# A change to a kernel

A Trainium2 kernel in Tile. Each change is traced through the code before it is run; then its result is given, and at the end why.

## The inputs

From the reference program:

~~~python
D_MODEL = 2048
BATCH = 1
SEQ = 512
DEPTH = 1
N_MIXERS = 2
N_HEADS = 16
HEAD_DIM = 128
N_KV_GROUPS = 4
HEADS_PER_GROUP = N_HEADS // N_KV_GROUPS
CMP_BLOCK = 32
CMP_STRIDE = 16
CMP_HIDDEN = 2 * HEAD_DIM
SEL_BLOCK = 64
SEL_TOPK = 16
WINDOW = 512
Q_BLOCK = 128
N_GATES = 3
KV_WIDTH = N_KV_GROUPS * HEAD_DIM
NSA_IN_COLS = N_HEADS * HEAD_DIM + 6 * KV_WIDTH + N_GATES * N_HEADS
REL_BUCKETS = 32
REL_MAX_DIST = 128
SSM_GROUP = 16
SSM_GROUPS = D_MODEL // SSM_GROUP
SSM_STATE = 64
D_FF = ((8 * D_MODEL + 2) // 3 + 255) // 256 * 256
N_NSA_LAYERS = (DEPTH + N_MIXERS - 1) // N_MIXERS
N_S5_LAYERS = DEPTH // N_MIXERS
RMS_EPS = 1e-6
NEG_INF = -1e30
FORCE_SCORE = 1e9
kernel_name = "nsa_s5_interleaved_hybrid"
_drawn_inputs = setup_inputs
def setup_inputs(seed: int = 0) -> dict:
    key = jax.random.key(seed)
    ks = jax.random.split(key, 32)
    def nrm(k, shape, scale):
        return jax.random.normal(k, shape, jnp.float32) * scale
    D, H, DH, G, N, C = D_MODEL, N_HEADS, HEAD_DIM, SSM_GROUPS, SSM_STATE, SSM_GROUP
    n_idx = jnp.arange(N, dtype=jnp.float32)
    return {
        "x": nrm(ks[0], (BATCH, SEQ, D), 1.0),
        "rel_bias": nrm(ks[1], (REL_BUCKETS, H), 0.2),
        "mix_norm_g": 1.0 + nrm(ks[2], (DEPTH, D), 0.02),
        "ffn_norm_g": 1.0 + nrm(ks[3], (DEPTH, D), 0.02),
        "final_norm_g": 1.0 + nrm(ks[4], (D,), 0.02),
        "nsa_w_in": nrm(ks[5], (N_NSA_LAYERS, D, NSA_IN_COLS), D ** -0.5),
        "nsa_w_out": nrm(ks[6], (N_NSA_LAYERS, H * DH, D), (H * DH) ** -0.5),
        "cmp_pos_k": nrm(ks[7], (N_NSA_LAYERS, CMP_BLOCK, DH), 0.1),
        "cmp_w1_k": nrm(ks[8], (N_NSA_LAYERS, CMP_BLOCK * DH, CMP_HIDDEN), (CMP_BLOCK * DH) ** -0.5),
        "cmp_w2_k": nrm(ks[9], (N_NSA_LAYERS, CMP_HIDDEN, DH), CMP_HIDDEN ** -0.5),
        "cmp_pos_v": nrm(ks[10], (N_NSA_LAYERS, CMP_BLOCK, DH), 0.1),
        "cmp_w1_v": nrm(ks[11], (N_NSA_LAYERS, CMP_BLOCK * DH, CMP_HIDDEN), (CMP_BLOCK * DH) ** -0.5),
        "cmp_w2_v": nrm(ks[12], (N_NSA_LAYERS, CMP_HIDDEN, DH), CMP_HIDDEN ** -0.5),
        "s5_A_re": -0.5 + nrm(ks[13], (N_S5_LAYERS, G, N), 0.01),
        "s5_A_im": math.pi * n_idx + nrm(ks[14], (N_S5_LAYERS, G, N), 0.01),
        "s5_log_dt": jax.random.uniform(ks[15], (N_S5_LAYERS, G), jnp.float32,
                                        math.log(1e-3), math.log(1e-1)),
        "s5_B_re": nrm(ks[16], (N_S5_LAYERS, G, N, C), (2 * C) ** -0.5),
        "s5_B_im": nrm(ks[17], (N_S5_LAYERS, G, N, C), (2 * C) ** -0.5),
        "s5_C_re": nrm(ks[18], (N_S5_LAYERS, G, C, N), (2 * N) ** -0.5),
        "s5_C_im": nrm(ks[19], (N_S5_LAYERS, G, C, N), (2 * N) ** -0.5),
        "s5_D": nrm(ks[20], (N_S5_LAYERS, D), 1.0),
        "s5_w_glu": nrm(ks[21], (N_S5_LAYERS, D, 2 * D), D ** -0.5),
        "ffn_w_in": nrm(ks[22], (DEPTH, D, 2 * D_FF), D ** -0.5),
        "ffn_w_out": nrm(ks[23], (DEPTH, D_FF, D), D_FF ** -0.5),
    }
def setup_inputs(seed=0):
    import zlib
    import numpy as np
    out = dict(_drawn_inputs(seed))
    spreads = {}
    factors = {'mix_norm_g': 8.0,
     'ffn_norm_g': 4.072,
     'final_norm_g': 8.207,
     'cmp_pos_k': 8.0,
     'cmp_pos_v': 8.0}
    for name, (base, spread) in spreads.items():
        noise = np.random.default_rng([zlib.crc32(name.encode()), seed]).standard_normal(out[name].shape)
        drawn = base * np.exp(spread * noise) if base else spread * noise
        out[name] = __import__('jax').numpy.asarray(drawn.astype(out[name].dtype))
    for name, factor in factors.items():
        out[name] = (out[name] * factor).astype(out[name].dtype)
    return out
~~~

## The kernel

This version passes the check below. Parts that the changes do not touch are left out, as marked.

~~~python
import math
from contextlib import ExitStack
import numpy as np
import concourse.bass as bass
import concourse.tile as tile
from concourse import mybir
from concourse._compat import with_exitstack
from concourse.masks import make_identity
F32 = mybir.dt.float32
F32R = mybir.dt.float32r
I32 = mybir.dt.int32
AF = mybir.ActivationFunctionType
OP = mybir.AluOpType
AX = mybir.AxisListType
PSUM = bass.MemoryType.PSUM
DRAM = bass.MemoryType.DRAM
S, D, H, DH, G, HPG = 512, 2048, 16, 128, 4, 4
NT, KC = S // 128, D // 128
WIN, DFF = 5168, 5632
NCMP, NB, MAXD = 31, 32, 128
EPS, NEG, SCALE = 1e-6, -1e30, DH ** -0.5
UL, CL = 640, 62
C_KC, C_VC, C_KS, C_VS, C_KW, C_VW, C_GL = (2048 + 512 * i for i in range(7))
RAW, CONV = 3, 4
N_SPILL = 4
NF = DFF // 128
N_PLAIN = 3
N_TAIL = 4
KEPT = (3, 8, 13, 17, 19)
SEVEN = [KEPT + x for x in ((5, 10, 15), (5, 10, 15, 0, 1, 2, 4)) + 2 * ((5, 10, 15, 0, 1, 2, 4, 6, 7),)]
ORDER = [tuple(range(22)),
         (3, 6, 5, 7, 0, 9, 8, 11, 10, 12, 1, 14, 13, 16, 2, 17, 15, 18, 4, 19, 20, 21),
         (5, 9, 3, 10, 11, 6, 12, 15, 8, 14, 0, 16, 13, 1, 18, 7, 17, 2, 19, 4, 20, 21),
         (5, 3, 10, 9, 15, 8, 0, 11, 1, 13, 2, 12, 4, 17, 6, 19, 7, 14, 16, 18, 20, 21)]
TP_GAP, HN_GAP = 40, 48
RESYNC = 14
SPREAD = 2560
def _bucket_onehot():
    def bucket(dist):
        n = np.maximum(dist, 0)
        f = np.float32
        big = (NB // 2 + (np.log(np.maximum(n, 1).astype(f) / f(NB // 2)) / f(math.log(MAXD / (NB // 2)))
                          * f(NB - NB // 2)).astype(np.int32))
        b = np.where(n < NB // 2, n, np.minimum(big, NB - 1))
        return np.where(dist >= 0, b, NB)
    b_idx, n_idx = np.meshgrid(np.arange(16), np.arange(CL), indexing="ij")
    dist = np.concatenate([511 - np.arange(UL), (465 + b_idx - 16 * n_idx).reshape(-1)])
    return (bucket(dist)[None, :] == np.arange(NB + 1)[:, None]).astype(np.float32)
def mat(t, row0, nk, col0, ncol, ld):
    return bass.AP(tensor=t.tensor, offset=t.offset + row0 * ld + col0,
                   ap=[[ld, 128], [128 * ld, nk], [1, ncol]])
class Weights:
    def __init__(self, nc, raw, conv, specs):
        self.nc, self.raw, self.conv, self.specs = nc, raw, conv, specs
        self.nd = self.ncv = self.nt = 0
        self.r, self.c, self.place, self.on_pool, self.low, self.sums = {}, {}, {}, set(), set(), {}
    def load(self):
        i = self.nd
        self.nd += 1
        nk, ncol, parts = self.specs[i]
        t = self.raw.tile([128, 1024], F32, name="raw")
        v = t[:, :nk * ncol].rearrange("p (k c) -> p k c", k=nk)
        for c0, c1, ap in parts:
            self.nc.sync.dma_start(v[:, :, c0:c1], ap)
        self.r[i] = v
    def split(self):
        i = self.ncv
        self.ncv += 1
        nk, ncol, _ = self.specs[i]
        if i in self.place:
            hi, lo = self.place.pop(i)
        else:
            c0 = 48 if i in self.low else 0
            hi = self.conv.tile([128, 1088], F32R, name="whi")[:, c0:]
            lo = self.conv.tile([128, 1088], F32R, name="wlo")[:, c0:]
        n = nk * ncol
        src = self.r.pop(i).rearrange("p k c -> p (k c)")
        rest = self.sums[i](src) if i in self.sums else None
        self.nc.scalar.activation(hi[:, :n], src, AF.Copy)
        eng = self.nc.gpsimd if i in self.on_pool else self.nc.vector
        eng.tensor_tensor(lo[:, :n], src, hi[:, :n].bitcast(F32), op=OP.subtract)
        self.c[i] = tuple(x[:, :n].rearrange("p (k c) -> p k c", k=nk) for x in (hi, lo))
        if rest:
            rest()
    def ahead(self, n):
        last = len(self.specs)
        while self.ncv < min(self.nt + n, last):
            if self.nd <= self.ncv:
                self.load()
            self.split()
        while self.nd < min(self.ncv + RAW, last):
            self.load()
    def take(self, ahead=2):
        self.ahead(ahead + 1)
        self.nt += 1
        return self.c.pop(self.nt - 1)
def granules(w_in, w1k, w1v, w_out, f_in, f_out):
    def cols(c0, n=256, k=4, kk=KC):
        return [(k, n, [(0, n, mat(w_in, 128 * k0, k, c0, n, WIN))]) for k0 in range(0, kk, k)]
    def two(ca, cb):
        return [(4, 256, [(0, 128, mat(w_in, 128 * k0, 4, ca, 128, WIN)),
                          (128, 256, mat(w_in, 128 * k0, 4, cb, 128, WIN))]) for k0 in range(0, KC, 4)]
    def mlp(w):
        return [(4, 256, [(0, 256, mat(w, 512 * i, 4, 0, 256, 256))]) for i in range(8)]
    def rows(w, ch, nk, c0, n):
        return (nk, n, [(0, n, mat(w, 128 * ch, nk, c0, n, D))])
    low = set()
    out = cols(C_KC) + cols(C_KC + 256) + cols(C_VC)
# ... lines 109 to 120 left out
    for g in range(G):
        out += cols(512 * g + 256)
        if g + 1 < G:
            c = 128 * (g + 1)
            out += two(C_KS + c, C_KW + c)
            low.update(range(len(out), len(out) + 4))
            out += two(C_VS + c, C_VW + c) + cols(512 * (g + 1))
    low.update(range(len(out), len(out) + 3 * N_SPILL))
    for cb in range(N_SPILL):
        out += [rows(w_out, 4 * i, 4, 256 * cb, 256) for i in range(3)]
    for cb in (2, 3):
        out += [rows(w_out, 2 * i, 2, 512 * cb, 512) for i in range(6)]
    marks = [len(out)]
    out += [rows(w_out, 12 + 2 * i, 2, 512 * cb, 512) for cb in range(4) for i in range(2)]
    for p in range(N_PLAIN):
        out += [(4, 256, [(0, 256, mat(f_in, 512 * i, 4, ffn_col(p), 256, 2 * DFF))]) for i in range(4)]
    return out, [rows(f_out, 2 * j, 2, 512 * b, 512) for b in range(4) for j in ORDER[b]], marks, low
def ffn_col(p):
    return 256 * (p // 2) + DFF * (p % 2)
@with_exitstack
def nsa_block(ctx: ExitStack, tc: tile.TileContext, x, rel_bias, mix_g, ffn_g, fin_g, w_in, w_out,
              pos_k, w1k, w2k, pos_v, w1v, w2v, f_in, f_out, onehot, out):
    nc = tc.nc
    mm, act, dve, pool = nc.tensor.matmul, nc.scalar.activation, nc.vector, nc.gpsimd
    ctx.enter_context(tc.manual_schedule())
    const = ctx.enter_context(tc.tile_pool(name="const", bufs=1))
    smallp = ctx.enter_context(tc.tile_pool(name="smallp", bufs=3))
    rawp = ctx.enter_context(tc.tile_pool(name="rawp", bufs=RAW))
    convp = ctx.enter_context(tc.tile_pool(name="convp", bufs=CONV))
    dram = ctx.enter_context(tc.tile_pool(name="dram", bufs=1, space=DRAM))
    front, early = ctx.enter_context(ExitStack()), ctx.enter_context(ExitStack())
    hnp = front.enter_context(tc.tile_pool(name="hnp", bufs=1))
    psx = early.enter_context(tc.tile_pool(name="psx", bufs=2, space=PSUM))
    specs, specs2, marks, low = granules(w_in, w1k, w1v, w_out, f_in, f_out)
    W = Weights(nc, rawp, convp, specs)
# ... lines 156 to 161 left out
    ident = const.tile([128, 128], F32, name="ident")
    make_identity(nc, ident)
    pool.memset(hnp.tile([128, HN_GAP], F32, name="hn_gap"), 0.0)
    hn_t = [hnp.tile([128, KC, S + 64], F32R, name=f"hn_{x}") for x in "hl"]
    hn_h, hn_l = (t[:, :, 16:16 + S] for t in hn_t)
    d_t = dram.tile([H, UL], F32, name="d_t")
    d_u = dram.tile([128, H * UL], F32, name="d_u")
    d_c = dram.tile([H, 16 * CL], F32, name="d_c")
    d_o = dram.tile([12, 2, 128, S], F32, name="d_o")
    d_h = dram.tile([S, 256 * N_SPILL], F32, name="d_h")
    d_r = dram.tile([NT, 128, D], F32, name="d_r")
    d_a = dram.tile([NF // 2, 128, 2 * S], F32, name="d_a")
    d_s = dram.tile([NF // 2, 2, 128, 1792], F32, name="d_s")
    def tok(t):
        return slice(128 * t, 128 * (t + 1))
    warm = const.tile([128, 1], F32, name="warm")
    epsc = const.tile([128, 1], F32, name="epsc")
    dve.memset(epsc, EPS)
    def rstd_steps(ss, y):
        a = smallp.tile([128, 1], F32, name="ms")
        b = smallp.tile([128, 1], F32, name="nt")
# ... lines 183 to 194 left out
    def rstd(ss):
        y = smallp.tile([128, 1], F32, name="rs")
        run(rstd_steps(ss, y))
        return y
    def scaled(src, y, gb, dst, n_pool):
        for j in range(4):
            c = slice(512 * j, 512 * (j + 1))
            if j < 4 - n_pool:
                dve.scalar_tensor_tensor(dst[:, c], src[:, c], y, gb[:, c], op0=OP.mult, op1=OP.mult)
            else:
                act(dst[:, c], src[:, c], AF.Copy, scale=y)
                pool.tensor_tensor(dst[:, c], dst[:, c], gb[:, c], op=OP.mult)
    def transposed(xn, js, tiles):
        ps = []
        for j, p in zip(js, tiles):
            p = p.rearrange("p (k c) -> p k c", k=4)
            for i in range(4):
                k = 4 * j + i
                nc.tensor.transpose(p[:, i], xn[:, 128 * k:128 * (k + 1)], ident)
            ps.append((slice(4 * j, 4 * j + 4), p))
        return ps
    def his(ps, t, to=None):
        for k, p in ps:
            act((to or (hn_h, hn_l))[0][:, k, tok(t)], p, AF.Copy)
    def los(ps, t, between=iter(()), to=None):
        h, l = to or (hn_h, hn_l)
        for k, p in ps:
            dve.tensor_tensor(l[:, k, tok(t)], p, h[:, k, tok(t)].bitcast(F32), op=OP.subtract)
            next(between, None)
            next(between, None)
    def turned(xn, js, t):
        ps = transposed(xn, js, [ps3.tile([128, 512], F32, name="pp") for _ in js])
        his(ps, t, n2_hl)
        los(ps, t, to=n2_hl)
    def three(o, ah, al, bh, bl, start, stop):
        mm(o, ah, bh, start=start, stop=False, skip_group_check=True)
        mm(o, ah, bl, start=False, stop=False, skip_group_check=True)
        mm(o, al, bh, start=False, stop=stop, skip_group_check=True)
    def ws(ps, gi, g, c0=0, c1=S, start=None, end=None, of=None):
        for u in range(2):
            cs = slice(128 * u, 128 * (u + 1))
            if end and gi == 3 and u:
                W.ahead(3)
            for k in range(4):
                kk = 4 * gi + k
                st = (kk == 0) if start is None else (start and kk == 0)
                three(ps[u][:, c0:c1], g[0][:, k, cs], g[1][:, k, cs],
                      *(x[:, kk, c0:c1] for x in of or (hn_h, hn_l)), st, kk == KC - 1)
                if end and gi == 3 and k == 3:
                    end(u)
                yield 650
    def run(gen):
        for _ in gen:
            pass
    def split_from(psum_ap, hi, lo, scale=None):
        if scale is None:
            act(hi, psum_ap, AF.Copy)
            dve.tensor_tensor(lo, psum_ap, hi.bitcast(F32), op=OP.subtract)
        else:
            act(hi, psum_ap, AF.Copy, scale=scale)
            dve.scalar_tensor_tensor(lo, psum_ap, scale, hi.bitcast(F32), op0=OP.mult, op1=OP.subtract)
    mixer = ctx.enter_context(ExitStack())
    keep = mixer.enter_context(tc.tile_pool(name="keep", bufs=1))
    qp = mixer.enter_context(tc.tile_pool(name="qp", bufs=3))
    gates = keep.tile([128, NT, H, 3], F32, name="gates")
    biasc = keep.tile([128, H, 55], F32, name="biasc")
    kcc_h = keep.tile([128, G, 32], F32R, name="kcc_h")
    kcc_l = keep.tile([128, G, 32], F32R, name="kcc_l")
    vcc = keep.tile([96, G, 128], F32R, name="vcc")
    KK, VV, Q = {}, {}, {}
    def kv_tiles(p, i):
        KK[i] = tuple(p.tile([128, 32 + 2 * S], F32R, name=f"k{i}{n}") for n in "hl")
        VV[i] = tuple(p.tile([128, NT, 256], F32R, name=f"v{i}{n}") for n in "hl")
    kv_tiles(keep, 0)
    def k_out(ps, i):
        kv = [k[:, 32:].rearrange("p (t b s) -> p b t s", b=2, s=128) for k in KK[i]]
        return lambda b: split_from(ps[b].rearrange("p (t s) -> p t s", s=128), kv[0][:, b], kv[1][:, b])
    def kc_out(g):
        for k, c in zip(KK[g % 2], (kcc_h, kcc_l)):
            act(k[:, :32], c[:, g].bitcast(F32), AF.Copy)
    def q_out(ps, h0):
        def end(u):
            Q[h0 + u] = tuple(qp.tile([128, S], F32R, name=f"q{n}") for n in "hl")
            split_from(ps[u], Q[h0 + u][0], Q[h0 + u][1], SCALE)
        return end
    with ExitStack() as st1:
        ps1 = st1.enter_context(tc.tile_pool(name="ps1", bufs=2, space=PSUM))
        turns = iter(range(1000))
        def proj_tiles(n=2):
            return [(ps1 if next(turns) % 4 > 1 else psx).tile([128, 512], F32, name="proj") for _ in range(n)]
        c0p = st1.enter_context(tc.tile_pool(name="c0p", bufs=1))
        posT = c0p.tile([128, 2, 32], F32, name="posT")
        pos = c0p.tile([32, 2, 128], F32, name="pos")
        tab = c0p.tile([H, UL + 16 * CL], F32, name="tab")
        with ExitStack() as st0:
            xp = st0.enter_context(tc.tile_pool(name="xp", bufs=1))
            xt = [xp.tile([128, D], F32, name=f"x{t}") for t in range(NT)]
            gb = xp.tile([128, D], F32, name="gb")
            junk = xp.tile([128, 1024], F32, name="junk")
            act(warm, epsc, AF.Sqrt)
            CUT = [(0, 1024, 1536, 2048)] + [(0, 1024, 2048)] * 3
            for t in range(NT):
                for c0, c1 in zip(CUT[t], CUT[t][1:]):
                    nc.sync.dma_start(xt[t][:, c0:c1], x[tok(t), c0:c1])
                if t:
                    W.load()
                else:
                    for i in range(2):
                        c = slice(1024 * i, 1024 * (i + 1))
                        nc.sync.dma_start(gb[:, c], mix_g[0:1, c].to_broadcast([128, 1024]))
            pool.dma_start(pos[:, 0], pos_k)
            pool.dma_start(pos[:, 1], pos_v)
            relt = xp.tile([NB + 1, H], F32, name="relt")
            oh = xp.tile([NB + 1, UL + 16 * CL], F32, name="oh")
            dve.memset(relt[NB:NB + 1, :], NEG)
            pool.dma_start(relt[:NB, :], rel_bias)
            pool.dma_start(oh, onehot)
            def squares(t, i):
                c0, c1 = CUT[t][i:i + 2]
                act(junk[:, :c1 - c0], xt[t][:, c0:c1], AF.Square, accum_out=ss[t][:, i:i + 1])
            ss = [xp.tile([128, len(CUT[t]) - 1], F32, name=f"ss{t}") for t in range(NT)]
            ys = [xp.tile([128, 1], F32, name=f"y{t}") for t in range(NT)]
            rs = [rstd_steps(ss[t], ys[t]) for t in range(NT)]
            def trs():
                return [ps1.tile([128, 512], F32, name=n) for n in ("tr", "mlp", "tr", "mlp")]
# ... lines 320 to 364 left out
            p = ps1.tile([128, 2, 32], F32, name="tr")
# ... lines 366 to 368 left out
            for c0, c1 in ((0, 512), (512, UL), (UL, UL + 496), (UL + 496, UL + 992)):
                p = ps1.tile([H, 512], F32, name="mlp" if c1 % 1024 == 512 or c1 == UL + 496 else "tr")
# ... lines 371 to 381 left out
        cp = st1.enter_context(tc.tile_pool(name="cp", bufs=1))
        blk_h = cp.tile([128, 32, G, 32], F32R, name="blk_h")
        blk_l = cp.tile([128, 32, G, 32], F32R, name="blk_l")
        kvT = cp.tile([128, G, S], F32, name="kvT")
        w2 = cp.tile([128, 2, 2, 128], F32, name="w2")
        hidT = cp.tile([128, 2, 128], F32, name="hidT")
# ... lines 388 to 391 left out
        def kv_out(ps, g0):
            return lambda u: act(kvT[:, g0 + u], ps[u], AF.Copy)
        def build_blk(i, g):
            f = cp.tile([128, 32, NCMP], F32, name="blkf", bufs=2)
            v = kvT[:, g].rearrange("p (c i) -> p i c", i=16)
            for a in range(2):
                dve.tensor_tensor(f[:, 16 * a:16 * a + 16], v[:, :, a:a + NCMP],
                                  posT[:, i, 16 * a:16 * a + 16].unsqueeze(2).to_broadcast([128, 16, NCMP]),
                                  op=OP.add)
            act(blk_h[:, :, g, :NCMP], f, AF.Copy)
            dve.tensor_tensor(blk_l[:, :, g, :NCMP], f, blk_h[:, :, g, :NCMP].bitcast(F32), op=OP.subtract)
        def mlp1(ps, gi, g):
            for k in range(4):
                i = 4 * gi + k
                three(ps, blk_h[:, i].rearrange("p g c -> p (g c)"), blk_l[:, i].rearrange("p g c -> p (g c)"),
                      g[0][:, k], g[1][:, k], i == 0, i == 31)
        def gelu(ps):
            h = cp.tile([128, 256], F32, name="hid")
            t = cp.tile([128, 256], F32, name="hidt")
            act(h, ps, AF.Copy)
            dve.tensor_mul(t, h, h)
            dve.tensor_scalar(t, t, 0.044715, 1.0, op0=OP.mult, op1=OP.add)
            dve.tensor_mul(t, t, h)
            act(t, t, AF.Tanh, scale=math.sqrt(2.0 / math.pi))
            dve.tensor_scalar(h, h, 0.5, None, op0=OP.mult)
            dve.scalar_tensor_tensor(h, t, 1.0, h, op0=OP.add, op1=OP.mult)
            return h
        def hid_T(h):
            p = ps1.tile([128, 2, 128], F32, name="tr")
            for j in range(2):
                nc.tensor.transpose(p[:, j], h[:, 128 * j:128 * (j + 1)], ident)
            act(hidT, p, AF.Copy)
# ... lines 424 to 435 left out
        ps, hk = proj_tiles(), ps1.tile([128, 256], F32, name="mlp")
# ... lines 437 to 448 left out
        ps, hv = proj_tiles(4), ps1.tile([128, 256], F32, name="mlp")
        ge = cp.tile([128, NT, 3, H], F32, name="ge")
        for i in range(8):
# ... lines 452 to 461 left out
            if i == 1:
                p = ps1.tile([128, 128], F32, name="tr")
# ... lines 464 to 473 left out
        rowm = cp.tile([128, 1], F32, name="rowm")
# ... lines 475 to 490 left out
        p = ps1.tile([96, G, 128], F32, name="tr")
# ... lines 492 to 497 left out
    with ExitStack() as st2:
        ap_ = st2.enter_context(tc.tile_pool(name="ap", bufs=2))
        ps2 = st2.enter_context(tc.tile_pool(name="ps2", bufs=2, space=PSUM))
        kv_tiles(ap_, 1)
        P = [ap_.tile([128, 96 + 256 * (t + 1)], F32, name=f"p{t}", bufs=1) for t in range(NT)]
        CX = [ap_.tile([128, 32], F32, name=f"cx{t}", bufs=1) for t in range(NT)]
# ... lines 504 to 506 left out
        def stage_tile():
            return ap_.tile([128, 1024], F32, name="stage", bufs=1)
        def proj2():
            return [psx.tile([128, 512], F32, name="proj") for _ in range(2)]
        def qpair(h0):
            ps = proj2()
            end = q_out(ps, h0)
            for i in range(4):
                yield from ws(ps, i, W.take(), end=end)
                if h0 == H - 2 and i < 3:
                    reload_o(i)
            done["n"] += 1
            yield None
        def kpair(g):
            ps = proj2()
            end = k_out(ps, g % 2)
            for i in range(4):
                yield from ws(ps, i, W.take(), end=end)
            kc_out(g)
            done["n"] += 1
            yield None
# ... lines 528 to 545 left out
        def reload_o(i):
            for part, t in enumerate((hn_h, hn_l)):
                nc.sync.dma_start(t[:, 4 * i:4 * i + 4].bitcast(F32),
                                  d_o[4 * i:4 * i + 4, part].rearrange("h p s -> p h s"))
# ... lines 550 to 571 left out
        def dense():
            for g in range(G):
                yield from qpair(4 * g + 2)
                if g + 1 < G:
                    yield from kpair(g + 1)
                    yield from vpair(g + 1)
                    yield from qpair(4 * g + 4)
            for cb in range(N_SPILL):
                yield from partial(cb)
        stream = dense()
        STEPS = 12
        def pump(h, step):
            at = h + (step + 4) / STEPS
            goal = 20800 * min(at, 13) + 18300 * max(at - 13, 0)
            while done["ns"] < goal:
                c = next(stream, None)
                if c is None:
                    return
                done["ns"] += c
        def drain_to(n):
            while done["n"] < n:
                c = next(stream, "end")
                if c == "end":
                    return
                done["ns"] += c or 0
        TB, HS = {}, {}
        sc = ps2.tile([128, 3, 512], F32, name="s", bufs=1).rearrange("p a c -> p (a c)")
        def load_bias(h):
            if h < H:
                TB[h] = ap_.tile([128, S], F32, name="tb", bufs=1)
                nc.sync.dma_start(TB[h], bass.AP(tensor=d_u.tensor, offset=d_u.offset + h * UL + 127,
                                                 ap=[[H * UL - 1, 128], [1, S]]))
        def offs(t):
            n = 128 * (t + 1)
            return n, (96, 96 + n)
        def scores(h, t):
            g, (n, off) = h // HPG, offs(t)
            (qh, ql), (kh, kl) = Q[h], KK[g % 2]
            if t == NT - 1:
                HS[h] = dict(
                    mx=ap_.tile([128, NT, 3], F32, name="mx"), sm=ap_.tile([128, NT, 3], F32, name="sm"))
# ... lines 613 to 629 left out
        def finish(h, t):
            r = HS[h]["sm"][:, t]
            dve.reciprocal(r, r)
            dve.tensor_mul(r, r, gates[:, t, h])
            for i, p in enumerate(HS[h].pop(t)):
                o = p
                if not i:
                    o = P[t][:, :96].rearrange("p (n c) -> p n c", n=3)[:, :, :NCMP]
                    p = p.unsqueeze(1).to_broadcast([128, 3, NCMP])
                dve.tensor_scalar(o, p, r[:, i:i + 1], None, op0=OP.mult)
        def turn(h, b, kt):
            pt = ps2.tile([128, 512], F32, name="pt")
            n = S - 128 * kt
            th = ap_.tile([128, 512], F32R, name="pth")
            tl = ap_.tile([128, 512], F32R, name="ptl")
# ... lines 645 to 654 left out
        def values(h, b, kt):
            s, g = HS[h], h // HPG
            first = "o" not in s
            if first:
                s["o"] = ps2.tile([128, 512], F32, name="o", bufs=1)
            th, tl = s.pop(("t", b, kt))
            o = s["o"][:, 128 * kt:]
            if b < 0:
                mm(o, vcc[:, g], th, start=first, stop=True, skip_group_check=True)
            else:
                vh, vl = (v[:, kt, 128 * b:128 * (b + 1)] for v in VV[g % 2])
                three(o, vh, vl, th, tl, first, False)
        def head_out(h):
            o = HS[h]["o"]
            if h < 12:
                f = [ap_.tile([128, S], F32R, name=f"of{i}", bufs=1) for i in range(2)]
                split_from(o, *f)
                for i in range(2):
                    nc.sync.dma_start(d_o[h, i], f[i].bitcast(F32))
            else:
                split_from(o, hn_h[:, h], hn_l[:, h])
            del HS[h]
# ... lines 677 to 715 left out
    accp = resid.enter_context(tc.tile_pool(name="accp", bufs=1))
    ps3 = early.enter_context(tc.tile_pool(name="ps3", bufs=4, space=PSUM))
    acc = accp.tile([128, NT, D], F32, name="acc")
    spill = 256 * N_SPILL
    nc.sync.dma_start(acc[:, :, spill:], x[:, spill:].rearrange("(t p) c -> p t c", p=128))
    nc.sync.dma_start(acc[:, :, :spill], d_h.rearrange("(t p) c -> p t c", p=128))
    def add(t, cb, p):
        a = acc[:, t, 512 * cb:512 * (cb + 1)]
        dve.tensor_tensor(a, a, p, op=OP.add)
    def tokmajor(po, w, lhs, first, last, t):
        for k in range(2):
            lh, ll = lhs(k)
            three(po, lh[:, tok(t)], ll[:, tok(t)], w[0][:, k], w[1][:, k], first and k == 0, last and k == 1)
    def out_tiles():
        return [psx.tile([128, 512], F32, name="proj") for _ in range(2)] + [
            ps3.tile([128, 512], F32, name="po", bufs=2) for _ in range(2)]
    def heads(i):
        return lambda k: (hn_h[:, 2 * i + k], hn_l[:, 2 * i + k])
    with tc.tile_pool(name="n2", bufs=1) as n2:
        act(warm, epsc, AF.Sqrt)
        gb2 = n2.tile([128, D], F32, name="gb2")
        nc.scalar.dma_start(gb2, ffn_g[0:1, :].to_broadcast([128, D]))
        xn = n2.tile([128, D + 16], F32, name="xn")
        wr_h = n2.tile([128, 6, 1024], F32R, name="wr_h")
        wr_l = n2.tile([128, 6, 1024], F32R, name="wr_l")
# ... lines 741 to 752 left out
        for t in range(NT):
            ss = smallp.tile([128, 4], F32, name="ss4")
            po = out_tiles()
            for cb in range(4):
                for i in range(2):
                    if t == 0:
                        w8.append(W.take(7 - len(w8)))
                    tokmajor(po[cb], w8[2 * cb + i], heads(6 + i), i == 0, i == 1, t)
                add(t, cb, po[cb])
                if cb == 3:
                    pool.dma_start(d_r[t], acc[:, t])
                if t and cb in (1, 2):
                    turned(xn, (2 * cb - 2, 2 * cb - 1), t - 1)
                junk = ps3.tile([128, 512], F32, name="pp")
                act(junk, acc[:, t, 512 * cb:512 * (cb + 1)], AF.Square, accum_out=ss[:, cb:cb + 1])
            scaled(acc[:, t], rstd(ss), gb2, xn, 1)
            W.ahead(min(t, 2))
        pa = [ps3.tile([128, 512], F32, name="pp") for _ in range(2)]
# ... lines 771 to 779 left out
    sp = front.enter_context(tc.tile_pool(name="sp", bufs=1))
    s_h = [sp.tile([128, KC // 2, 256], F32R, name=f"s{i}h") for i in range(3)]
    s_l = [sp.tile([128, KC // 2, 256], F32R, name=f"s{i}l") for i in range(3)]
    tp = ctx.enter_context(tc.tile_pool(name="tp", bufs=2, side="right"))
    ep = front.enter_context(tc.tile_pool(name="ep", bufs=2, side="right"))
    T1, T2 = slice(0, 256), slice(256, 512)
    def f32(t):
        return t.bitcast(F32)
    def sub(o, a, b):
        dve.tensor_tensor(o, a, b, op=OP.subtract)
    def plus(o, a, b):
        dve.tensor_tensor(o, a, b, op=OP.add)
    S4 = {}
    def sums(tmp):
        def flat(t):
            return t[:, :1024].rearrange("p (k c) -> p k c", k=4)
        a21, s4 = (flat(tp.tile([128, 1600], F32, name="thi")) for _ in range(2))
        s1, a11 = (flat(tp.tile([128, 1600], F32, name="tlo")) for _ in range(2))
        for u in range(2):
            a12 = s4 if u else tmp.tile([128, 4, 256], F32, name="s4")
            k = [slice(8 * u, 8 * u + 4), slice(8 * u + 4, 8 * u + 8)]
            o = slice(4 * u, 4 * u + 4)
            def quarter(t, half, c):
                plus(t, f32(hn_h[:, k[half], c]), f32(hn_l[:, k[half], c]))
            def parts(i, t):
                act(s_h[i][:, o], t, AF.Copy)
                yield
                sub(s_l[i][:, o], t, f32(s_h[i][:, o]))
            quarter(a21, 0, T2)
            yield
            quarter(s1, 1, T2)
            yield
            plus(s1, s1, a21)
            yield from parts(0, s1)
            yield
            quarter(a11, 0, T1)
            yield
            quarter(a12, 1, T1)
            yield
            sub(a21, a11, a21)
            yield from parts(2, a21)
            yield
            sub(s1, s1, a11)
            yield from parts(1, s1)
            yield
            sub(a12, a12, s1)
            S4[u] = a12
            yield
    E = {}
    def gate_out(p):
        return E[p][:, :4].rearrange("p a c -> p (a c)")
    def plain_out(p, ps):
        E[p] = ep.tile([128, 6, 256], F32, name="E")
        for u in range(2):
            o = gate_out(p)[:, 512 * u:512 * (u + 1)]
            if p % 2:
                dve.tensor_tensor(o, gate_out(p - 1)[:, 512 * u:512 * (u + 1)], ps[u], op=OP.mult)
            else:
                act(o, ps[u], AF.Silu)
        if p % 2:
            keep_a(p)
    def keep_a(p):
        pool.dma_start(d_a[p // 2], gate_out(p))
        del E[p], E[p - 1]
    n_raw = [0]
    raws, prod = {}, {}
    def load_unit(q):
        p, u = N_PLAIN + q // 2, q % 2
        v = []
        for i in range(2):
            n_raw[0] += 1
            t = (tp.tile([128, 1024], F32, name="rawx", bufs=1) if n_raw[0] % 4 == 0 else
                 rawp.tile([128, 1024], F32, name="raw"))
            v.append(t.rearrange("p (k c) -> p k c", k=4))
            nc.sync.dma_start(v[i], mat(f_in, 128 * (8 * u + 4 * i), 4, ffn_col(p), 256, 2 * DFF))
        raws[q] = v
    def split_unit(q):
        ra, rb = raws.pop(q)
        b11, b12, b21, b22 = ra[:, :, :128], ra[:, :, 128:], rb[:, :, :128], rb[:, :, 128:]
        ttf = tp.tile([128, 1536], F32, name="tt", bufs=1)
        tt = ttf.rearrange("p (n k c) -> p n k c", n=3, k=4)
        sub(tt[:, 0], b22, b12)
        sub(b12, b12, b11)
        plus(tt[:, 1], tt[:, 0], b11)
        sub(tt[:, 2], b21, tt[:, 1])
        out = []
        for r in (ra, rb):
            r = r.rearrange("p k c -> p (k c)")
            h, l = (convp.tile([128, 1088], F32R, name=f"w{n}")[:, :1024] for n in ("hi", "lo"))
            act(h, r, AF.Copy)
            sub(l, r, f32(h))
            out.append([x.rearrange("p (k c) -> p k c", k=4) for x in (h, l)])
        c0 = 0 if q % RESYNC else 32
        h, l = (tp.tile([128, 1600], F32R, name=f"t{n}")[:, c0:c0 + 1536] for n in ("hi", "lo"))
        act(h, ttf, AF.Copy)
        sub(l, ttf, f32(h))
        t3, t2, t4 = ([x.rearrange("p (n k c) -> p n k c", n=3, k=4)[:, n] for x in (h, l)] for n in range(3))
        def cols(x, c):
            return [y[:, :, 128 * c:128 * (c + 1)] for y in x]
# ... lines 879 to 881 left out
    HOME = dict(p1=(0, 0), p4=(0, 1), p2=(1, 0), p6=(1, 1), p5=(2, 0), p3=(2, 1), p7=(3, 0))
    def products(q):
        p, u = q // 2, q % 2
        if not u:
            banks[p] = [pf.tile([128, 512], F32, name=f"f{i}").rearrange("p (a c) -> p a c", a=2)
                        for i in range(4)]
        order = ("p1", "p5", "p2", "p3", "p7", "p6", "p4") if p else ("p1", "p5", "p2", "p7", "p6", "p4", "p3")
        for n in order:
# ... lines 890 to 892 left out
            for k in range(4):
# ... lines 894 to 898 left out
                else:
                    i = ("p5", "p6", "p7").index(n)
                    a = [x[:, ks] for x in (s_h[i], s_l[i])]
                three(o, bh[:, k], bl[:, k], *a, u == 0 and k == 0 and n in ("p1", "p2", "p5", "p7"),
                      u == 1 and k == 3)
        del prod[q]
    def merge(p):
        A, B, C, F = banks.pop(p)
        p += N_PLAIN
        e = E[p] = ep.tile([128, 6, 256], F32, name="E")
        def both(x):
            return x.unsqueeze(1).to_broadcast([128, 2, 256])
        act(e[:, 1], A[:, 0], AF.Copy)
        plus(e[:, 0:5:4], both(e[:, 1]), B)
        plus(e[:, 5], e[:, 4], F[:, 0])
# ... lines 914 to 921 left out
    NQ = 2 * (2 * NF // 2 - N_PLAIN)
    with tc.tile_pool(name="tmp", bufs=1) as tmp:
        todo = sums(tmp)
        def some(n):
            for _ in range(n):
                next(todo, None)
        for i in range(4):
            run(ws(pa, i, gs[i], 256, 512, start=False, of=n2_hl))
            W.ahead(min(i + 1, 3))
            some(1 if i < 3 else 2)
        for p in range(N_PLAIN):
            if p:
                pa = [ps3.tile([128, 512], F32, name="pp") for _ in range(2)]
# ... lines 935 to 946 left out
        for u in range(2):
            k = slice(8 * u, 8 * u + 4)
            act(hn_h[:, k, T2], S4[u], AF.Copy)
            sub(hn_l[:, k, T2], S4[u], f32(hn_h[:, k, T2]))
    early.close()
    pf = ctx.enter_context(tc.tile_pool(name="pf", bufs=2, space=PSUM))
    W2 = Weights(nc, rawp, convp, specs2)
    pool.memset(tp.tile([128, TP_GAP], F32, name="gap", bufs=1), 0.0)
    seq = [(b, j) for b in range(4) for j in ORDER[b]]
    NU = len(seq)
    a_raw, a_hl, seven, passing = {}, {}, {}, []
    held, free = {}, {"rawx": -1, "tt": -1}
    for n, (b, j) in enumerate(seq):
        home = "tt"
        if j not in SEVEN[b]:
            home = min(free, key=free.get)
            held[n] = home, free[home]
        free[home] = n
    def load_a(m):
        for n, (home, after) in held.items():
            if after == m:
                t = tp.tile([128, 1024 if home == "rawx" else 1536], F32, name=home, bufs=1)
                a_raw[n] = t[:, :2 * S]
                nc.sync.dma_start(a_raw[n], d_a[seq[n][1]])
    def split_a(n):
        if n in held:
            if n >= NU - N_TAIL:
                h, l = (asl.tile([128, 1792], F32R, name=f"a{x}")[:, 48:48 + 2 * S] for x in "hl")
            else:
                h, l = (tp.tile([128, 1600], F32R, name=f"t{x}")[:, :2 * S] for x in ("hi", "lo"))
            act(h, a_raw[n], AF.Copy)
            sub(l, a_raw.pop(n), f32(h))
            a_hl[n] = h, l
        elif n < NU:
            a_hl[n] = seven[seq[n][1]] if seq[n][1] in KEPT else passing.pop(0)
        load_a(n)
    t_hl = {}
    def weight_sums(n):
        def first(r):
            b11, b12, b21, b22 = (r[:, 256 * i:256 * (i + 1)] for i in range(4))
            ttf = tp.tile([128, 1536], F32, name="tt", bufs=1)[:, :768]
            c0 = 0 if n and seq[n - 1][1] in SEVEN[seq[n - 1][0]] else 32
            tt = ttf.rearrange("p (n c) -> p n c", n=3)
            sub(tt[:, 0], b22, b12)
            sub(b12, b12, b11)
            plus(tt[:, 1], tt[:, 0], b11)
            sub(tt[:, 2], b21, tt[:, 1])
            def rest():
                h, l = (tp.tile([128, 1600], F32R, name=f"t{x}")[:, c0:c0 + 768] for x in ("hi", "lo"))
                act(h, ttf, AF.Copy)
                sub(l, ttf, f32(h))
                t_hl[n] = [x.rearrange("p (n c) -> p n c", n=3) for x in (h, l)]
            return rest
        return first
    for n, (b, j) in enumerate(seq):
        if j in SEVEN[b]:
            W2.sums[n] = weight_sums(n)
    for q in range(NQ):
# ... lines 1005 to 1017 left out
    late = ctx.enter_context(tc.tile_pool(name="late", bufs=1))
    acc = late.tile([128, NT, D], F32, name="acc")
    late.tile([128, 16], F32, name="late_gap")
    asl = ctx.enter_context(tc.tile_pool(name="asl", bufs=len(KEPT)))
    ast = ctx.enter_context(tc.tile_pool(name="ast", bufs=2))
    late2 = ctx.enter_context(tc.tile_pool(name="late2", bufs=1))
    ss = [late2.tile([128, 4], F32, name=f"sf{t}") for t in range(NT)]
    scratch = acc[:, :, 1536:]
    forms = [n for n, (b, j) in enumerate(seq) if j in SEVEN[b] and (not b or j not in SEVEN[b - 1])]
    visits = [n for n, (b, j) in enumerate(seq) if j in SEVEN[b] and j not in KEPT]
    def load_form(i):
        if i < len(forms):
            nc.sync.dma_start(scratch[:, :2], d_a[seq[forms[i]][1]].rearrange("p (n c) -> p n c", n=2))
        else:
            pool.dma_start(scratch, d_r[:, :, 1536:].rearrange("t p c -> p t c"))
    def form(j):
        a, m = scratch[:, :2], scratch[:, 2:]
        a11, a21, a12, a22 = a[:, 0, :256], a[:, 0, 256:], a[:, 1, :256], a[:, 1, 256:]
        s1, s3, s2, s4 = m[:, 0, :256], m[:, 0, 256:], m[:, 1, :256], m[:, 1, 256:]
        h, l = ((asl if j in KEPT else ast).tile([128, 1792], F32R, name=f"a{x}") for x in "hl")
        plus(s1, a21, a22)
        sub(s3, a11, a21)
        sub(s2, s1, a11)
        sub(s4, a12, s2)
        for c0, c1, src in ((0, 256, a11), (256, 768, a[:, 1]), (768, 1792, m)):
            oh, ol = h[:, c0:c1], l[:, c0:c1]
            if c1 - c0 == 1024:
                oh, ol = (x.rearrange("p (n c) -> p n c", n=2) for x in (oh, ol))
            act(oh, src, AF.Copy)
            sub(ol, src, f32(oh))
        if j not in KEPT:
            for i, x in enumerate((h, l)):
                pool.dma_start(d_s[j, i], x.bitcast(F32))
        keep_seven(j, h, l)
    def keep_seven(j, h, l):
        x = [x.rearrange("p (n c) -> p n c", n=7) for x in (h, l)]
        if j in KEPT:
            seven[j] = x
        else:
            passing.append(x)
    n_visit = [0]
    def load_seven(n):
        while n_visit[0] < len(visits):
            v = visits[n_visit[0]]
            if v in forms or sum(x > n for x in visits[:n_visit[0]]) >= 2:
                break
            h, l = (ast.tile([128, 1792], F32R, name=f"a{x}") for x in "hl")
            for i, x in enumerate((h, l)):
                pool.dma_start(x.bitcast(F32), d_s[seq[v][1], i])
            keep_seven(seq[v][1], h, l)
            n_visit[0] += 1
    pool.dma_start(acc[:, :, :1536], d_r[:, :, :1536].rearrange("t p c -> p t c"))
    load_form(0)
    def prepare(n):
        if n in forms:
            form(seq[n][1])
            load_form(forms.index(n) + 1)
            n_visit[0] += n in visits
    def plain_tile(n, w, t, first, last):
        for k in range(2):
            ah, al = (x[:, S * k:S * (k + 1)][:, tok(t)] for x in a_hl[n])
            three(po[t], ah, al, w[0][:, k], w[1][:, k], first and k == 0, last and k == 1)
    L = dict(p1=0, p2=1, p4=2, p5=3, p7=4, p6=5, p3=6)
    def seven_unit(n, w, first):
        b = [[x[:, i, 256 * c:256 * (c + 1)] for x in w] for i in range(2) for c in range(2)]
        th, tl = t_hl.pop(n)
        right = dict(p1=b[0], p5=b[1], p2=b[2], p3=b[3], p7=(th[:, 0], tl[:, 0]), p6=(th[:, 1], tl[:, 1]),
                     p4=(th[:, 2], tl[:, 2]))
        for name in ("p7", "p6", "p1", "p5", "p2", "p3", "p4"):
            for u in range(2):
                if name in qs:
                    o, new = qs[name][:, 256 * u:256 * (u + 1)], seq[n][1] == first and u == 0
                else:
                    o = po[2 * (name == "p4") + u][:, 256 * (name == "p3"):][:, :256]
                    new = not started and name != "p3"
                lh, ll = (x[:, L[name], 128 * u:128 * (u + 1)] for x in a_hl[n])
                three(o, lh, ll, *right[name], new, False)
    def merge_sums(b):
        c = slice(512 * b, 512 * b + 256), slice(512 * b + 256, 512 * b + 512)
        m = late2.tile([128, 1024], F32, name="m")
        u2, u3 = m[:, :512], m[:, 512:]
        def halves(x):
            return x.rearrange("p (u c) -> p u c", u=2)
        act(u3, qs["p1"], AF.Copy)
        plus(u2, u3, qs["p6"])
        plus(acc[:, :2, c[0]], acc[:, :2, c[0]], halves(u3))
        plus(u3, u2, qs["p7"])
        plus(acc[:, 2:, c[0]], acc[:, 2:, c[0]], halves(u3))
        mm2 = m.rearrange("p (a c) -> p a c", a=2)
        plus(mm2, mm2, qs["p5"].unsqueeze(1).to_broadcast([128, 2, 512]))
        plus(acc[:, :, c[1]], acc[:, :, c[1]], m.rearrange("p (t c) -> p t c", t=4))
    def ready(b):
        c = slice(512 * b, 512 * (b + 1))
        gf = late2.tile([128, 512], F32, name="gf")
        pool.dma_start(gf, fin_g[None, c].to_broadcast([128, 512]))
        yield
        for t in range(NT):
            junk = late2.tile([128, 1024], F32, name="m")[:, :512]
            act(junk, acc[:, t, c], AF.Square, accum_out=ss[t][:, b:b + 1])
            dve.tensor_tensor(acc[:, t, c], acc[:, t, c], gf, op=OP.mult)
            yield
    w8, todo = [], iter(())
    n, na = 0, 1
    for b in range(4):
        units = ORDER[b][:-N_TAIL] if b == 3 else ORDER[b]
        po = [pf.tile([128, 512], F32, name=f"f{i}") for i in range(4)]
        qs = {x: pf.tile([128, 512], F32, name=f"f{i}") for i, x in enumerate(("p1", "p5", "p6", "p7"))}
        first7 = next(j for j in units if j in SEVEN[b])
        last7 = [j for j in units if j in SEVEN[b]][-1]
        started = False
        for i, j in enumerate(units):
            left = len(units) - 1 - i if b == 3 else 9
            prepare(n + 1)
            w = W2.take(max(1, 3 - left))
            while na <= n + 1 + max(0, 2 - left):
                split_a(na)
                na += 1
            if j in SEVEN[b]:
                seven_unit(n, w, first7)
            else:
                for t in range(NT):
                    plain_tile(n, w, t, not started, b < 3 and i == len(units) - 1)
            started = True
            if j == last7:
                merge_sums(b)
            load_seven(n)
            if i >= 2:
                next(todo, None)
            n += 1
        if b < 3:
            for t in range(NT):
                add(t, b, po[t])
            todo = ready(b)
    c = slice(1536, 2048)
    gf = late2.tile([128, 512], F32, name="gf")
    pool.dma_start(gf, fin_g[None, c].to_broadcast([128, 512]))
    act(warm, epsc, AF.Sqrt)
    for t in range(NT):
        for i in range(N_TAIL):
            if t == 0:
                w8.append(W2.take(N_TAIL - 1 - i))
                if na < NU:
                    split_a(na)
                    na += 1
            plain_tile(n + i, w8[i], t, False, i == N_TAIL - 1)
        add(t, 3, po[t])
        act(po[t], acc[:, t, c], AF.Square, accum_out=ss[t][:, 3:4])
        dve.tensor_tensor(acc[:, t, c], acc[:, t, c], gf, op=OP.mult)
        y = rstd(ss[t])
        for cb in range(4):
            c4 = slice(512 * cb, 512 * (cb + 1))
            src = acc[:, t, c4]
            if cb % 2:
                act(src, src, AF.Copy, scale=y)
            else:
                dve.tensor_scalar(src, src, y, None, op0=OP.mult)
            (nc.scalar if cb % 2 else nc.sync).dma_start(out[tok(t), c4], src)
_INS = ["x", "rel_bias", "mix_norm_g", "ffn_norm_g", "final_norm_g", "nsa_w_in", "nsa_w_out",
        "cmp_pos_k", "cmp_w1_k", "cmp_w2_k", "cmp_pos_v", "cmp_w1_v", "cmp_w2_v", "ffn_w_in", "ffn_w_out"]
_FLAT = {"x", "nsa_w_in", "nsa_w_out", "cmp_pos_k", "cmp_w1_k", "cmp_w2_k", "cmp_pos_v", "cmp_w1_v",
         "cmp_w2_v", "ffn_w_in", "ffn_w_out"}
def kernel(**inputs):
# ... lines 1180 to 1183 left out
    def give(name, a):
        arrays[name] = a
        args.append(nc.dram_tensor(name, a.shape, mybir.dt.from_np(a.dtype), kind="ExternalInput").ap())
# ... lines 1187 to 1190 left out
    args.append(nc.dram_tensor("out_0", (1, S, D), F32, kind="ExternalOutput").ap()[0])
# ... lines 1192 to 1196 left out
~~~

## The check

Each version is built for the chip and then run in the instruction-level simulator with its race detector on. The run must end, and the outputs must be finite and agree with the reference within bounds. A version can fail by a data race, a semaphore race, a deadlock, NaN or inf, wrong values, a read of memory that it has not written, or a refusal by the build. The simulator fills memory that was never written with NaN and refuses most reads of bytes that still belong to an earlier tile. Tile gives a tile its slot at its first write; tiles of one tag take their slots in the order in which the code first writes them, while other ready work may be reordered; a deadlock over slots is found when the kernel is built.

## Change 1, to the kernel above

~~~diff
--- before.py
+++ after.py
@@ -26,12 +26,12 @@
 NF = DFF // 128
 N_PLAIN = 3
 N_TAIL = 4
-KEPT = (3, 8, 13, 17, 19)
-SEVEN = [KEPT + x for x in ((5, 10, 15), (5, 10, 15, 0, 1, 2, 4)) + 2 * ((5, 10, 15, 0, 1, 2, 4, 6, 7),)]
+KEPT = (3, 8, 13, 16, 18)
+SEVEN = [KEPT + x for x in ((6, 11), (6, 11, 0, 1, 2, 4)) + 2 * ((6, 11, 0, 1, 2, 4, 5, 7),)]
 ORDER = [tuple(range(22)),
-         (3, 6, 5, 7, 0, 9, 8, 11, 10, 12, 1, 14, 13, 16, 2, 17, 15, 18, 4, 19, 20, 21),
-         (5, 9, 3, 10, 11, 6, 12, 15, 8, 14, 0, 16, 13, 1, 18, 7, 17, 2, 19, 4, 20, 21),
-         (5, 3, 10, 9, 15, 8, 0, 11, 1, 13, 2, 12, 4, 17, 6, 19, 7, 14, 16, 18, 20, 21)]
+         (3, 5, 6, 7, 0, 9, 8, 10, 1, 12, 11, 13, 14, 2, 16, 15, 17, 4, 18, 19, 20, 21),
+         (6, 9, 3, 11, 10, 5, 8, 12, 0, 13, 14, 1, 15, 7, 16, 2, 17, 18, 4, 19, 20, 21),
+         (6, 9, 3, 11, 10, 0, 8, 1, 12, 2, 13, 4, 14, 5, 16, 7, 18, 15, 17, 19, 20, 21)]
 TP_GAP, HN_GAP = 40, 48
 RESYNC = 14
 SPREAD = 2560
@@ -1022,40 +1022,56 @@
     ast = ctx.enter_context(tc.tile_pool(name="ast", bufs=2))
     late2 = ctx.enter_context(tc.tile_pool(name="late2", bufs=1))
     ss = [late2.tile([128, 4], F32, name=f"sf{t}") for t in range(NT)]
-    scratch = acc[:, :, 1536:]
+    n_visit = [0]
+    scratch = [acc[:, :, 1024:1536], acc[:, :, 1536:]]
     forms = [n for n, (b, j) in enumerate(seq) if j in SEVEN[b] and (not b or j not in SEVEN[b - 1])]
     visits = [n for n, (b, j) in enumerate(seq) if j in SEVEN[b] and j not in KEPT]
+    n_early = sum(n < 2 * len(ORDER[0]) for n in forms)
+    form_raw = [scratch[i % 2 if i < n_early else 1] for i in range(len(forms))]
+    def load_residual(c):
+        pool.dma_start(acc[:, :, c], d_r[:, :, c].rearrange("t p c -> p t c"))
     def load_form(i):
-        if i < len(forms):
-            nc.sync.dma_start(scratch[:, :2], d_a[seq[forms[i]][1]].rearrange("p (n c) -> p n c", n=2))
-        else:
-            pool.dma_start(scratch, d_r[:, :, 1536:].rearrange("t p c -> p t c"))
-    def form(j):
-        a, m = scratch[:, :2], scratch[:, 2:]
+        nc.sync.dma_start(form_raw[i][:, :2], d_a[seq[forms[i]][1]].rearrange("p (n c) -> p n c", n=2))
+    def form(i):
+        j = seq[forms[i]][1]
+        a, m = form_raw[i][:, :2], form_raw[i][:, 2:]
         a11, a21, a12, a22 = a[:, 0, :256], a[:, 0, 256:], a[:, 1, :256], a[:, 1, 256:]
         s1, s3, s2, s4 = m[:, 0, :256], m[:, 0, 256:], m[:, 1, :256], m[:, 1, 256:]
         h, l = ((asl if j in KEPT else ast).tile([128, 1792], F32R, name=f"a{x}") for x in "hl")
+        if forms[i] in visits:
+            n_visit[0] += 1
+        keep_seven(j, h, l)
+        parts = [(h[:, :256], l[:, :256], a11), (h[:, 256:768], l[:, 256:768], a[:, 1]),
+                 tuple(x[:, 768:].rearrange("p (n c) -> p n c", n=2) for x in (h, l)) + (m,)]
         plus(s1, a21, a22)
         sub(s3, a11, a21)
         sub(s2, s1, a11)
         sub(s4, a12, s2)
-        for c0, c1, src in ((0, 256, a11), (256, 768, a[:, 1]), (768, 1792, m)):
-            oh, ol = h[:, c0:c1], l[:, c0:c1]
-            if c1 - c0 == 1024:
-                oh, ol = (x.rearrange("p (n c) -> p n c", n=2) for x in (oh, ol))
+        for oh, _, src in parts[:2]:
             act(oh, src, AF.Copy)
+        yield
+        for oh, ol, src in parts[:2]:
             sub(ol, src, f32(oh))
+        act(parts[2][0], m, AF.Copy)
+        yield
+        sub(parts[2][1], m, f32(parts[2][0]))
         if j not in KEPT:
-            for i, x in enumerate((h, l)):
-                pool.dma_start(d_s[j, i], x.bitcast(F32))
-        keep_seven(j, h, l)
+            for k, x in enumerate((h, l)):
+                pool.dma_start(d_s[j, k], x.bitcast(F32))
+        later = [k for k in range(i + 1, len(forms)) if form_raw[k] is form_raw[i]]
+        if later:
+            load_form(later[0])
+        if i + 1 == n_early:
+            load_residual(slice(1024, 1536))
+        if i + 1 == len(forms):
+            load_residual(slice(1536, 2048))
+        yield
     def keep_seven(j, h, l):
         x = [x.rearrange("p (n c) -> p n c", n=7) for x in (h, l)]
         if j in KEPT:
             seven[j] = x
         else:
             passing.append(x)
-    n_visit = [0]
     def load_seven(n):
         while n_visit[0] < len(visits):
             v = visits[n_visit[0]]
@@ -1066,13 +1082,10 @@
                 pool.dma_start(x.bitcast(F32), d_s[seq[v][1], i])
             keep_seven(seq[v][1], h, l)
             n_visit[0] += 1
-    pool.dma_start(acc[:, :, :1536], d_r[:, :, :1536].rearrange("t p c -> p t c"))
+    load_residual(slice(0, 1024))
     load_form(0)
-    def prepare(n):
-        if n in forms:
-            form(seq[n][1])
-            load_form(forms.index(n) + 1)
-            n_visit[0] += n in visits
+    load_form(1)
+    forming = {n: form(i) for i, n in enumerate(forms)}
     def plain_tile(n, w, t, first, last):
         for k in range(2):
             ah, al = (x[:, S * k:S * (k + 1)][:, tok(t)] for x in a_hl[n])
@@ -1092,7 +1105,7 @@
                     new = not started and name != "p3"
                 lh, ll = (x[:, L[name], 128 * u:128 * (u + 1)] for x in a_hl[n])
                 three(o, lh, ll, *right[name], new, False)
-    def merge_sums(b):
+    def merge_sums(b, qs):
         c = slice(512 * b, 512 * b + 256), slice(512 * b + 256, 512 * b + 512)
         m = late2.tile([128, 1024], F32, name="m")
         u2, u3 = m[:, :512], m[:, 512:]
@@ -1117,7 +1130,7 @@
             dve.tensor_tensor(acc[:, t, c], acc[:, t, c], gf, op=OP.mult)
             yield
     w8, todo = [], iter(())
-    n, na = 0, 1
+    n, na, pending = 0, 1, None
     for b in range(4):
         units = ORDER[b][:-N_TAIL] if b == 3 else ORDER[b]
         po = [pf.tile([128, 512], F32, name=f"f{i}") for i in range(4)]
@@ -1127,11 +1140,16 @@
         started = False
         for i, j in enumerate(units):
             left = len(units) - 1 - i if b == 3 else 9
-            prepare(n + 1)
             w = W2.take(max(1, 3 - left))
             while na <= n + 1 + max(0, 2 - left):
                 split_a(na)
                 na += 1
+            if pending is not None:
+                merge_sums(*pending)
+                pending = None
+            for k in (2, 3, 4):
+                if n + k in forming:
+                    next(forming[n + k])
             if j in SEVEN[b]:
                 seven_unit(n, w, first7)
             else:
@@ -1139,9 +1157,9 @@
                     plain_tile(n, w, t, not started, b < 3 and i == len(units) - 1)
             started = True
             if j == last7:
-                merge_sums(b)
+                pending = b, qs
             load_seven(n)
-            if i >= 2:
+            if i >= 4:
                 next(todo, None)
             n += 1
         if b < 3:
~~~

### Trace

1. The diff, hunk by hunk.
 - Constants: new `KEPT`, `SEVEN`, `ORDER`. These drive `seq`, `held`, `W2.sums`, `forms` and `visits`.
 - Scratch hunk: two scratch areas in `acc` (columns 1024:1536 and 1536:2048), `form_raw`, `n_early`, `load_residual`. `form` becomes a generator with three yields and writes tags `ah`/`al` of `asl` (5 slots) or `ast` (2 slots).
 - Startup hunk: residual loads for columns 0:1024, `load_form(0)`, `load_form(1)`, and a dict `forming`. `prepare` goes.
 - `merge_sums(b, qs)` takes its banks as an argument.
 - Loop hunks: `pending`, the deferred merge, `next(forming[n + k])` for k = 2, 3, 4, and `todo` starting at `i >= 4`.

2. The constants. Each `ORDER` row has 22 entries.
 - Block 0 is `tuple(range(22))` with `SEVEN[0]` = 3, 8, 13, 16, 18, 6, 11, so its forms fall at n = 3, 6, 8, 11, 13, 16, 18.
 - Block 1 adds 0, 1, 2, 4 at indices 4, 8, 13, 17, so n = 26, 30, 35, 39.
 - Block 2 adds 5 and 7 at indices 5 and 13, so n = 49, 57.
 - Block 3 adds none.
 `forms` therefore has 13 entries. Those below 44 number 11, so `n_early` = 11.
 The entries of `form_raw` alternate areas 0, 1, 0, ... up to i = 10 (area 0). Entries 11 and 12 use area 1.

3. Do the `ast` slots suffice? `visits` begins 6, 11, 24, 26, 30, 32, 35, 39, 44, 47, 49, 52, 55, 57. A form takes its slot at its first step, four units before use.
 - At n = 7 the form for 11 starts. `load_seven(7)` counts one pending visit and loads 24 into the slot of visit 6, already consumed.
 - At n = 22 the form for 26 takes the slot of 11, with 24 and 26 live.
 - At n = 26 the form for 30 takes the slot of 24. Then `load_seven(26)` runs after unit 26 and loads 32.
 - At n = 31 the form for 35 takes the slot of 30.
 - At n = 45 the form for 49 has only 47 beside it. At n = 53 the form for 57 has only 55.
 No point needs three live pairs, and `passing` is appended in visit order because `n_visit` rises and `keep_seven` runs in the first step. The slots close with the test `sum(x > n ...) >= 2`.

4. The deferred merge. In block 0 `last7` is 18, so `pending = b, qs` is set at n = 18 and `merge_sums(*pending)` runs at n = 19, before `add(t, b, po[t])` and `ready(b)`. In block 3 `units` has 18 entries, and unit 18 is at index 16, so the merge falls at index 17, the last trip. Every merge runs, with its own `qs` passed explicitly. `todo` has five yields, and `i >= 4` leaves enough trips in each block. This closes.

5. The residual columns. Area 0 is overwritten by `load_residual(slice(1024, 1536))` when i = 10 ends (form at 39, third step at n = 37). Block 2 first adds into those columns at its merge after n = 62. Area 1 is reloaded when i = 12 ends (n = 55), before block 3. Both come in time, provided that third steps are reached.

6. How many steps does each generator get? The call is
 `for k in (2, 3, 4): if n + k in forming: next(forming[n + k])`.
 A form for unit f is advanced at n = f−4, f−3 and f−2. For f = 6 that is n = 2, 3, 4: three advances. For f = 57 it is n = 53, 54, 55. For the first form, f = 3, the trips would be n = −1, 0, 1, and `n, na, pending = 0, 1, None` starts at 0. So:
 - n = 0: keys 2, 3, 4. Key 3 exists, first advance.
 - n = 1: keys 3, 4, 5. Key 3 exists, second advance.
 - n = 2: keys 4, 5, 6. Key 3 is not visited.
 Does another line prime it? `forming = {n: form(i) ...}` only creates the generators, and a generator body does not start on creation. The printed loop and the lines after it hold no other `next(forming...)`. The omitted lines 1005 to 1017 precede the definition of `forming`. So form 0 receives two advances out of three.

7. What do two advances leave undone? The first writes `plus(s1, ...)` to `sub(s4, ...)` and the high halves of columns 0:768. The second writes the low halves of 0:768 and `act(parts[2][0], m, AF.Copy)`, the high half of 768:1792. The third holds
 `sub(parts[2][1], m, f32(parts[2][0]))`,
 the only writer of `l[:, 768:]`, and `load_form(later[0])`, which for i = 0 is form 2. Neither runs for i = 0.

8. Who reads those bytes? `keep_seven(3, h, l)` ran in the first step, so `seven[3]` exists, and `split_a(3)` at n = 2 sets `a_hl[3]` to it without any check of completeness. At n = 3 `seven_unit` uses `L = dict(p1=0, p2=1, p4=2, p5=3, p7=4, p6=5, p3=6)`. Its loop starts with p7, so `ll = x[:, 4, ...]` is columns 1024:1280 of the low tile, followed by p6, p5 and p3 at blocks 5, 3 and 6. All four lie in 768:1792. `three` passes `ll` as the stationary operand `al` of its third matmul.
 The low tile is the first `al` of `asl`, so nothing written earlier under that tile covers these columns. The bytes either were never written or still hold data of the tiles that used the space before. No ordering can supply the missing write, so the fault occurs on every schedule.

9. A second consequence follows. Form 2 (unit 8) starts at n = 4 on area 0, which still holds the `d_a` row of unit 3. Its result would be the wrong activation for unit 8, finite but wrong. From there the chain recovers, because form 2's third step loads form 4. This comes after n = 3.

10. Remaining places. `parts` and the two scratch views keep legal shapes: `m` is [128, 2, 512], and the rearranged target is the same. The engines are unchanged, SBUF on DVE and ACT. The `asl` tail tiles reuse slots of kept units whose last uses lie in block 3 before the tail; the first reuses the slot of unit 3, last read at n = 68. No deadlock shows in the printed lines. `weight_sums` takes its column offset from whether the previous unit is in `SEVEN`, which the new lists feed consistently.

11. Weighing. The first fault met is the read at n = 3 of `l[:, 768:]` of unit 3, whose only writer sits in a generator step that never executes; it is certain on every schedule. The stale scratch for unit 8 ranks second. Should the old bytes be NaN rather than owned by another tile, the read is still of memory not written. The forecast is a read of unwritten or foreign memory.

Verdict before the run: it reads memory that it has not written, or goes out of bounds (chance of passing: 3 in 100).

### Result

The version read memory that it had not written, or went out of bounds.

~~~text
RuntimeError: Attempt to read data for sbuf tensor al_17924 (id: 1716) accessed memory that's potentially conflicting with
  - hn_l_85 (line 165, id: 9)
~~~

## Trying a fix

Steps 6 to 8 found it: `al_17924` (id 1716) is unit 3's low tile, columns 768:1792 unwritten, over the old bytes of `hn_l_85` (line 165, id 9). Only form 3 lacks an advance, at n = -1, so one `next` before the loop supplies it.

~~~diff
--- before.py
+++ after.py
@@ -1087,4 +1087,5 @@
     load_form(1)
     forming = {n: form(i) for i, n in enumerate(forms)}
+    next(forming[forms[0]])
     def plain_tile(n, w, t, first, last):
         for k in range(2):
~~~

Form 3 now takes its three steps before the loop, at n = 0 and at n = 1. Its low tile is complete before n = 3, and the row of unit 8 is loaded before n = 4. Every other form starts at n = 2 or later. Recounting the two `ast` slots, the reloads and the merges shows no further fault. The remaining risk lies in left-out lines and in the earlier start of the first form. Chance of passing: 88 in 100.

The patched version passed the check.

The pass confirms that the one missing advance was the fault; it was not run on a chip. The patch cures it: form 3 gets its third step at n = 1, which also loads the row of unit 8 before form 8 starts at n = 4. It gives up no part of the change. The other forms, the deferred merge and the reloads stay as they were, and no printed place needs the same mend.

## Why change 1 failed

The rule is the code's own: a line in a generator writes its bytes only if enough `next` calls reach it, while `keep_seven` in the first step hands out the tiles whether or not they are complete. In the passing kernel `prepare(n + 1)` ran the whole form in one call, at n = 2 for unit 3, before `seven_unit` at n = 3. A chip would be harmed too, as `three` would multiply leftover bytes into unit 3's products (not run).

The trace in hindsight. Steps 6 to 8 decided it. The counts of forms (13, 11 early), the visits and the merges recount correctly. Step 3 is inexact on the slots: a form's first step writes only its `ah` tile, and its `al` tile is first written, and so takes its slot, in the second step. Thus the `al` of visit 24 (loaded at n = 7) is written before that of visit 11 (n = 8). Still no point needs three live pairs, so the conclusion stands.

Step 8 left open whether the bytes were unwritten or foreign; the message settles it as bytes last held by another tile. The second fault, in step 9 (unit 8 formed from unit 3's row), comes from the same missing step. The patched version does not have it, because `load_form(2)` now runs at n = 1.

To carry over. When one call is split into generator steps advanced at fixed lookaheads, count the advances of the first items: those closer to the loop's start than the largest lookahead get fewer, and their last step may hold a write or a load that others need.
